# A change to a kernel

A Trainium2 kernel in raw Bass for eight cores. Each change is traced through the code before it is run; then its result is given, and at the end why.

## The inputs

From the reference program:

~~~python
D_MODEL = 1024
BATCH = 8
SEQ = 4096
DEPTH = 1
DEC_BATCH = 2
DEC_SEQ = 16384
PAST_LEN = 128
ATTN_WIDTH = D_MODEL // 2
CONV_WIDTH = D_MODEL - ATTN_WIDTH
HEAD_DIM = 64
N_ATTN_HEADS = ATTN_WIDTH // HEAD_DIM
ATTN_CONFIGS = ((128, 1), (512, 4), (2048, 16))
BLK = 64
CONV_K = 3
D_FF = ((int(math.ceil(8 * D_MODEL / 3)) + 255) // 256) * 256
IN_WIDTH = 3 * ATTN_WIDTH + 3 * CONV_WIDTH
ALPHA = (2.0 * DEPTH) ** 0.25
BETA = (8.0 * DEPTH) ** -0.25
LN_EPS = 1e-5
NEG = -1e30
kernel_name = "hymba_dilated_attn_shortconv_deepnorm_encoder"
def setup_inputs(seed: int = 0) -> dict:
    key = jax.random.key(seed)
    ks = jax.random.split(key, 16)
    f32 = jnp.float32
    nrm = lambda k, s: jax.random.normal(k, s, dtype=f32)
    return {
        "x_prompt": nrm(ks[0], (BATCH, SEQ, D_MODEL)),
        "x_sample": nrm(ks[1], (DEC_BATCH, DEC_SEQ, D_MODEL)),
        "w_in": nrm(ks[2], (D_MODEL, IN_WIDTH)) * D_MODEL ** -0.5,
        "conv_w": nrm(ks[3], (CONV_K, CONV_WIDTH)) * CONV_K ** -0.5,
        "g_attn": 1.0 + 0.02 * nrm(ks[4], (ATTN_WIDTH,)),
        "g_conv": 1.0 + 0.02 * nrm(ks[5], (CONV_WIDTH,)),
        "w_o": nrm(ks[6], (D_MODEL, D_MODEL)) * (D_MODEL ** -0.5) * BETA,
        "ln1_g": 1.0 + 0.02 * nrm(ks[7], (D_MODEL,)),
        "ln1_b": 0.02 * nrm(ks[8], (D_MODEL,)),
        "w_gate": nrm(ks[9], (D_MODEL, D_FF)) * D_MODEL ** -0.5,
        "w_up": nrm(ks[10], (D_MODEL, D_FF)) * D_MODEL ** -0.5,
        "w_down": nrm(ks[11], (D_FF, D_MODEL)) * (D_FF ** -0.5) * BETA,
        "ln2_g": 1.0 + 0.02 * nrm(ks[12], (D_MODEL,)),
        "ln2_b": 0.02 * nrm(ks[13], (D_MODEL,)),
    }
~~~

## The kernel

This version passes the check below. Parts that the changes do not touch are left out, as marked.

~~~python
import math
from contextlib import ExitStack
import numpy as np
import concourse.bass as bass
import concourse.mybir as mybir
from concourse.bass_utils import run_bass_kernel_spmd
F32 = mybir.dt.float32
BF16 = mybir.dt.bfloat16
ALU = mybir.AluOpType
AF = mybir.ActivationFunctionType
D = 1024
DFF = 2816
NF = DFF // 128
NOWN = 8192
WIN = 6144
HALO = 1024
ALPHA = 2.0 ** 0.25
LN_EPS = 1e-5
NEGB = -30000.0
NMB = 117
CFG = (1, 4, 16)
class _Op:
    __slots__ = ("eng", "fn", "deps", "signal", "ordinal", "dma_key", "dma_ord")
    def __init__(self, eng, fn):
        self.eng = eng
        self.fn = fn
        self.deps = []
        self.signal = False
        self.ordinal = 0
        self.dma_key = None
        self.dma_ord = 0
class Prog:
    ENGS = ("tensor", "vector", "scalar", "gpsimd", "sync")
    def __init__(self, nc, es, dma_keys):
# ... lines 35 to 39 left out
        self.esem = {e: es.enter_context(nc.semaphore("pe_" + e)) for e in self.ENGS}
        self.dsem = {k: es.enter_context(nc.semaphore("dq_%d" % i)) for i, k in enumerate(dma_keys)}
# ... lines 42 to 46 left out
        self.nops = 0
    def op(self, eng, fn, reads=(), writes=(), dma=None):
        o = _Op(eng, fn)
        deps = []
        for r in reads:
            w = self.last_w.get(r)
            if w is not None:
                deps.append(w)
        for wk in writes:
            w = self.last_w.get(wk)
            if w is not None:
                deps.append(w)
            deps.extend(self.readers.get(wk, ()))
        if self.barrier_deps[eng]:
            deps.extend(self.barrier_deps[eng])
            self.barrier_deps[eng] = []
        seen = set()
        for d in deps:
            if id(d) in seen:
                continue
            seen.add(id(d))
            if d.dma_key is None and d.eng == "tensor" and eng == "tensor" and dma is None:
                continue
            o.deps.append(d)
            d.signal = True
        if dma is not None:
            o.dma_key = dma
            self.dma_counts[dma] += 1
            o.dma_ord = self.dma_counts[dma]
            o.signal = True
            self.last_dma[dma] = o
        self.pending[eng].append(o)
        self.last_op[eng] = o
        for r in reads:
            self.readers.setdefault(r, []).append(o)
        for wk in writes:
            self.last_w[wk] = o
            self.readers[wk] = []
        self.nops += 1
        return o
    def flush(self, final=False):
# ... lines 88 to 102 left out
        def run(en, eng):
# ... lines 104 to 124 left out
            if final:
                for k, n in self.dma_counts.items():
                    if n and waited.get(("d", k), 0) < 16 * n and en in ("sync",):
                        eng.wait_ge(dsem[k], 16 * n)
        with nc.Block() as block:
            @block.tensor
            def _(e):
                run("tensor", e)
            @block.vector
            def _(e):
                run("vector", e)
            @block.scalar
            def _(e):
                run("scalar", e)
            @block.gpsimd
            def _(e):
                run("gpsimd", e)
            @block.sync
            def _(e):
                run("sync", e)
# ... lines 145 to 148 left out
        for e in self.ENGS:
            self.barrier_deps[e] = list(bar)
def sl(start, n, step=1):
    return slice(start, start + (n - 1) * step + 1, step)
def build_nc(phases=("1a", "1b", "2"), dbg=False):
    SK = "ExternalOutput" if dbg else "Internal"
    nc = bass.Bass("TRN2", target_bir_lowering=False)
    dt = nc.dram_tensor
    xo = dt("xo", [NOWN, D], F32, kind="ExternalInput").ap()
    xh = dt("xh", [2 * HALO, D], F32, kind="ExternalInput").ap()
    mb_d = dt("mb", [128, 2 * NMB], F32, kind="ExternalInput").ap()
    etab_d = dt("etab", [128, 3 * 4 * 512], F32, kind="ExternalInput").ap()
    ident_d = dt("ident", [128, 128], F32, kind="ExternalInput").ap()
    w_in_d = dt("w_in", [D, 3 * D], F32, kind="ExternalInput").ap()
    w_o_d = dt("w_o", [D, D], F32, kind="ExternalInput").ap()
    w_gate_d = dt("w_gate", [D, DFF], F32, kind="ExternalInput").ap()
    w_up_d = dt("w_up", [D, DFF], F32, kind="ExternalInput").ap()
    w_down_d = dt("w_down", [DFF, D], F32, kind="ExternalInput").ap()
    cw_d = dt("cw", [128, 12], F32, kind="ExternalInput").ap()
    gcol_d = dt("gcol", [128, 8], F32, kind="ExternalInput").ap()
    lnp_d = dt("lnp", [128, 4 * D], F32, kind="ExternalInput").ap()
    lncol_d = dt("lncol", [128, 16], F32, kind="ExternalInput").ap()
    yo = dt("yo", [NOWN, D], F32, kind="ExternalOutput").ap()
    qs = dt("qs", [4, 128, NOWN], BF16, kind=SK).ap()
    ks = dt("ks", [4, 128, 2 * WIN], BF16, kind=SK).ap()
    vs = dt("vs", [4, 128, 2 * WIN], BF16, kind=SK).ap()
    ys = dt("ys", [4, 128, NOWN], BF16, kind=SK).ap()
    ats = dt("ats", [4, 128, NOWN], BF16, kind=SK).ap()
    wgu = dt("wgu", [NF, 128, 2 * 8 * 128], BF16, kind=SK).ap()
    dma_keys = (["xt%d" % i for i in range(8)] + ["st%d" % i for i in range(12)] + ["yst0", "yst1", "zero"]
                + ["c_%s" % n for n in ("mb", "et", "id", "cw", "gc", "ln", "win", "wo", "wo2", "wd", "lc")]
                + ["wgu_c%d" % i for i in range(4)]
                + ["ld_q0", "ld_q1", "ld_k0", "ld_k1", "ld_v0", "ld_v1", "at0", "at1"]
                + ["a2_0", "a2_1", "y2_0", "y2_1", "x2_0", "x2_1", "x2_2", "x2_3", "wr0", "wr1", "wr2", "wr3",
                   "o2_0", "o2_1"])
    with ExitStack() as top:
        P = Prog(nc, top, dma_keys)
        identf = top.enter_context(nc.sbuf_tensor("identf", [128, 128], F32))
        identb = top.enter_context(nc.sbuf_tensor("identb", [128, 128], BF16))
        mbt = top.enter_context(nc.sbuf_tensor("mbt", [128, 2 * NMB], F32))
        cwt = top.enter_context(nc.sbuf_tensor("cwt", [128, 12], F32))
        gct = top.enter_context(nc.sbuf_tensor("gct", [128, 8], F32))
        lnc = top.enter_context(nc.sbuf_tensor("lnc", [128, 16], F32))
        def PS(b):
            return ("ps", b)
        P.op("sync", lambda e: e.dma_start(out=identf[:], in_=ident_d), writes=["identf"], dma="c_id")
        P.op("sync", lambda e: e.dma_start(out=mbt[:], in_=mb_d), writes=["mbt"], dma="c_mb")
        P.op("sync", lambda e: e.dma_start(out=cwt[:], in_=cw_d), writes=["cwt"], dma="c_cw")
        P.op("sync", lambda e: e.dma_start(out=gct[:], in_=gcol_d), writes=["gct"], dma="c_gc")
        P.op("sync", lambda e: e.dma_start(out=lnc[:], in_=lncol_d), writes=["lnc"], dma="c_lc")
        P.op("vector", lambda e: e.tensor_copy(out=identb[:], in_=identf[:]), reads=["identf"], writes=["identb"])
        with ExitStack() as s1:
          if "1a" in phases:
            sb = lambda name, shape, dtp: s1.enter_context(nc.sbuf_tensor("a_" + name, shape, dtp))
            ps = [s1.enter_context(nc.psum_tensor("psa%d" % i, [128, 512], F32)) for i in range(8)]
            win = sb("win", [128, 8, 3 * D], BF16)
            xt = [sb("xt%d" % i, [128, D], F32) for i in range(8)]
            xT = [sb("xT%d" % i, [128, 8, 512], BF16) for i in range(2)]
            st = [sb("st%d" % i, [128, 512], BF16) for i in range(12)]
            gcs = [sb("gcs%d" % i, [128, 512], F32) for i in range(2)]
            hb = [sb("hb%d" % i, [128, 4, 514], F32) for i in range(3)]
            gbb = [sb("gbb%d" % i, [128, 4, 512], F32) for i in range(2)]
            ct = sb("ct", [128, 4, 512], F32)
            t0 = sb("t0", [128, 4, 512], F32)
            yst = [sb("yst%d" % i, [128, 4, 512], BF16) for i in range(2)]
            zt = sb("zt", [128, 1024], BF16)
            for cb in (1, 2, 0, 5, 3, 4):
                P.op("gpsimd", (lambda cb: lambda e: e.dma_start(out=win[:, :, cb * 512:(cb + 1) * 512], in_=w_in_d[:, cb * 512:(cb + 1) * 512].rearrange("(k p) n -> p k n", p=128)))(cb),
                     writes=[("win", cb), "win_ser"], dma="c_win")
            for f in range(NF if "nowgu" not in phases else 0):
                for g, wsrc in enumerate((w_gate_d, w_up_d)):
                    src = wsrc[:, f * 128:(f + 1) * 128].rearrange("(k p) n -> p k n", p=128)
                    dst = wgu[f, :, g * 1024:(g + 1) * 1024].rearrange("p (k n) -> p k n", k=8)
                    P.op("gpsimd", (lambda dst, src: lambda e: e.dma_start(out=dst, in_=src))(dst, src),
                         writes=[("wgu_all", (2 * f + g) % 4)], dma="wgu_c%d" % ((2 * f + g) % 4))
            P.op("vector", lambda e: e.memset(zt[:], 0.0), writes=["zt"])
            for hp in range(4):
                for side in (0, WIN - HALO):
                    for dst_t in (ks, vs):
                        P.op("sync", (lambda d_: lambda e: e.dma_start(out=d_, in_=zt[:]))(dst_t[hp, :, side:side + HALO]),
                             reads=["zt"], dma="zero")
            cnt = {"xt": 0, "st": 0, "tpb": 0, "pjb": 0, "gcs": 0, "yst": 0, "alt": 0}
            def evac(dst, src, psb, reads=(), writes=()):
                cnt["alt"] += 1
                if cnt["alt"] % 2:
                    P.op("scalar", lambda e: e.activation(out=dst, in_=src, func=AF.Copy), reads=reads, writes=[PS(psb)] + list(writes))
                else:
                    P.op("vector", lambda e: e.tensor_copy(out=dst, in_=src), reads=reads, writes=[PS(psb)] + list(writes))
            def conv_finalize(c, n, slot_h, slot_g):
                h = hb[slot_h]
                ysl = cnt["yst"] % 2
                cnt["yst"] += 1
                for j in range(4):
                    hk, gk = ("hb", slot_h, j), ("gbb", slot_g, j)
                    P.op("gpsimd", (lambda j: lambda e: e.tensor_scalar(out=ct[:, j, :], in0=h[:, j, 1:513], scalar1=cwt[:, 3 * j + 1:3 * j + 2], scalar2=0.0, op0=ALU.mult, op1=ALU.add))(j),
                         reads=[hk, "cwt"], writes=[("ct", j)])
                    P.op("gpsimd", (lambda j: lambda e: e.tensor_scalar(out=t0[:, j, :], in0=h[:, j, 0:512], scalar1=cwt[:, 3 * j:3 * j + 1], scalar2=0.0, op0=ALU.mult, op1=ALU.add))(j),
                         reads=[hk, ("hbg", slot_h), "cwt"], writes=[("t0", j)])
                    P.op("gpsimd", (lambda j: lambda e: e.tensor_tensor(out=ct[:, j, :], in0=ct[:, j, :], in1=t0[:, j, :], op=ALU.add))(j),
                         reads=[("t0", j)], writes=[("ct", j)])
                    P.op("gpsimd", (lambda j: lambda e: e.tensor_scalar(out=t0[:, j, :], in0=h[:, j, 2:514], scalar1=cwt[:, 3 * j + 2:3 * j + 3], scalar2=0.0, op0=ALU.mult, op1=ALU.add))(j),
                         reads=[hk, ("hbg", slot_h), "cwt"], writes=[("t0", j)])
                    P.op("gpsimd", (lambda j: lambda e: e.tensor_tensor(out=ct[:, j, :], in0=ct[:, j, :], in1=t0[:, j, :], op=ALU.add))(j),
                         reads=[("t0", j)], writes=[("ct", j)])
                    P.op("gpsimd", (lambda j: lambda e: e.tensor_tensor(out=yst[ysl][:, j, :], in0=ct[:, j, :], in1=gbb[slot_g][:, j, :], op=ALU.mult))(j),
                         reads=[("ct", j), gk], writes=[("yst", ysl)])
                g0 = c * 4096 + (n - 2) * 512
                for j in range(4):
                    P.op("sync", (lambda j: lambda e: e.dma_start(out=ys[j, :, g0:g0 + 512], in_=yst[ysl][:, j, :]))(j),
                         reads=[("yst", ysl)], dma="yst%d" % ysl)
            def tile_src(c, n):
                if 2 <= n <= 9:
                    return xo, c * 4096 + (n - 2) * 512
                if n < 2:
                    return xh, n * 512
                return xh, HALO + (n - 10) * 512
            all_tiles = []
            for c in range(2 if "notiles" not in phases else 0):
                tl = list(range(2, 10)) if c == 0 else list(range(12))
                if "fewtiles" in phases:
                    tl = tl[:2]
                if ("c0only" in phases and c == 1) or ("c1only" in phases and c == 0):
                    continue
                all_tiles += [(c, n) for n in tl]
            def xload(ti):
                if ti >= len(all_tiles):
                    return
                c_, n_ = all_tiles[ti]
                src_, r0_ = tile_src(c_, n_)
                for tt in range(4):
                    xs = (ti * 4 + tt) % 8
                    P.op("sync", (lambda xs, rr, src_: lambda e: e.dma_start(out=xt[xs][:], in_=src_[rr:rr + 128, :]))(xs, r0_ + tt * 128, src_),
                         writes=[("xt", xs)], dma="xt%d" % xs)
            xload(0)
            xload(1)
            tile_ctr = [0]
            for c in range(2 if "notiles" not in phases else 0):
                tiles = list(range(2, 10)) if c == 0 else list(range(12))
                if "fewtiles" in phases:
                    tiles = tiles[:2]
                if "c0only" in phases and c == 1:
                    continue
                if "c1only" in phases and c == 0:
                    continue
                prev_h = None
                for n in tiles:
                    own = 2 <= n <= 9
                    if own:
                        src, r0 = xo, c * 4096 + (n - 2) * 512
                    elif n < 2:
                        src, r0 = xh, n * 512
                    else:
                        src, r0 = xh, HALO + (n - 10) * 512
                    xTs = (c * 12 + n) % 2
                    ti = tile_ctr[0]
                    tile_ctr[0] += 1
                    for tt in range(4):
                        xs = (ti * 4 + tt) % 8
                        for kg in range(2):
                            b = cnt["tpb"] % 2
                            cnt["tpb"] += 1
                            for kk in range(4):
                                k = kg * 4 + kk
                                P.op("tensor", (lambda b, kk, xs, k: lambda e: e.transpose(out=ps[b][:, kk * 128:(kk + 1) * 128], in_=xt[xs][:, k * 128:(k + 1) * 128], identity=identf[:]))(b, kk, xs, k),
                                     reads=[("xt", xs), "identf"], writes=[PS(b)])
                            evac(xT[xTs][:, kg * 4:(kg + 1) * 4, tt * 128:(tt + 1) * 128],
                                 ps[b][:, :].rearrange("p (k t) -> p k t", k=4), b, writes=[("xT", xTs, tt, kg)])
                    xload(ti + 2)
                    need_uc = own or (c == 1 and n in (1, 10))
                    groups = []
                    if own:
                        groups += [("q", j) for j in range(4)]
                    groups += [("k", j) for j in range(4)] + [("v", j) for j in range(4)]
                    if need_uc:
                        hs = n % 3
                        gs = n % 2
                    for kind, j in groups:
                        col0 = {"q": 0, "k": 512, "v": 1024}[kind] + j * 128
                        b = 2 + cnt["pjb"] % 6
                        cnt["pjb"] += 1
                        for k in range(8):
                            P.op("tensor", (lambda b, k, col0, xTs: lambda e: e.matmul(ps[b][:, :], lhsT=win[:, k, col0:col0 + 128], rhs=xT[xTs][:, k, :], start=(k == 0), stop=(k == 7)))(b, k, col0, xTs),
                                 reads=[("win", col0 // 512)] + [("xT", xTs, t_, k // 4) for t_ in range(4)], writes=[PS(b)])
                        ss = cnt["st"] % 12
                        cnt["st"] += 1
                        evac(st[ss][:], ps[b][:, :], b, writes=[("st", ss)])
                        if kind == "q":
                            dst = qs[j, :, c * 4096 + (n - 2) * 512: c * 4096 + (n - 1) * 512]
                        elif kind == "k":
                            dst = ks[j, :, c * WIN + n * 512: c * WIN + (n + 1) * 512]
                        else:
                            dst = vs[j, :, c * WIN + n * 512: c * WIN + (n + 1) * 512]
                        P.op("sync", (lambda dst, ss: lambda e: e.dma_start(out=dst, in_=st[ss][:]))(dst, ss),
                             reads=[("st", ss)], dma="st%d" % ss)
                    if need_uc:
                        for j in range(4):
                            bgc = 2 + cnt["pjb"] % 6
                            cnt["pjb"] += 1
                            col0 = 2560 + j * 128
                            for k in range(8):
                                P.op("tensor", (lambda b, k, col0, xTs: lambda e: e.matmul(ps[b][:, :], lhsT=win[:, k, col0:col0 + 128], rhs=xT[xTs][:, k, :], start=(k == 0), stop=(k == 7)))(bgc, k, col0, xTs),
                                     reads=[("win", col0 // 512)] + [("xT", xTs, t_, k // 4) for t_ in range(4)], writes=[PS(bgc)])
                            gsl = cnt["gcs"] % 2
                            cnt["gcs"] += 1
                            P.op("scalar", (lambda gsl, b: lambda e: e.activation(out=gcs[gsl][:], in_=ps[b][:, :], func=AF.Copy))(gsl, bgc),
                                 writes=[PS(bgc), ("gcs", gsl)])
                            bu = 2 + cnt["pjb"] % 6
                            cnt["pjb"] += 1
                            col0 = 1536 + j * 128
                            for k in range(8):
                                P.op("tensor", (lambda b, k, col0, xTs: lambda e: e.matmul(ps[b][:, :], lhsT=win[:, k, col0:col0 + 128], rhs=xT[xTs][:, k, :], start=(k == 0), stop=(k == 7)))(bu, k, col0, xTs),
                                     reads=[("win", col0 // 512)] + [("xT", xTs, t_, k // 4) for t_ in range(4)], writes=[PS(bu)])
                            P.op("vector", (lambda hs, j, b, gsl: lambda e: e.tensor_tensor(out=hb[hs][:, j, 1:513], in0=ps[b][:, :], in1=gcs[gsl][:], op=ALU.mult))(hs, j, bu, gsl),
                                 reads=[("gcs", gsl)], writes=[PS(bu), ("hb", hs, j)])
                            if own:
                                bg = 2 + cnt["pjb"] % 6
                                cnt["pjb"] += 1
                                col0 = 2048 + j * 128
                                for k in range(8):
                                    P.op("tensor", (lambda b, k, col0, xTs: lambda e: e.matmul(ps[b][:, :], lhsT=win[:, k, col0:col0 + 128], rhs=xT[xTs][:, k, :], start=(k == 0), stop=(k == 7)))(bg, k, col0, xTs),
                                         reads=[("win", col0 // 512)] + [("xT", xTs, t_, k // 4) for t_ in range(4)], writes=[PS(bg)])
                                P.op("scalar", (lambda gs, j, b: lambda e: e.activation(out=gbb[gs][:, j, :], in_=ps[b][:, :], func=AF.Copy))(gs, j, bg),
                                     writes=[PS(bg), ("gbb", gs, j)])
                        hkeys = [("hb", hs, j) for j in range(4)]
                        if prev_h is not None and prev_h[0] == n - 1:
                            ph = prev_h[1]
                            P.op("vector", (lambda hs, ph: lambda e: e.tensor_copy(out=hb[hs][:, :, 0:1], in_=hb[ph][:, :, 512:513]))(hs, ph),
                                 reads=[("hb", ph, j) for j in range(4)], writes=[("hbg", hs)])
                            P.op("vector", (lambda hs, ph: lambda e: e.tensor_copy(out=hb[ph][:, :, 513:514], in_=hb[hs][:, :, 1:2]))(hs, ph),
                                 reads=hkeys, writes=[("hbg", ph)])
                            if 2 <= n - 1 <= 9:
                                conv_finalize(c, n - 1, ph, (n - 1) % 2)
                        else:
                            P.op("vector", (lambda hs: lambda e: e.memset(hb[hs][:, :, 0:1], 0.0))(hs), writes=[("hbg", hs)])
                        prev_h = (n, hs)
                        if c == 0 and n == 9:
                            P.op("vector", (lambda hs: lambda e: e.memset(hb[hs][:, :, 513:514], 0.0))(hs), writes=[("hbg", hs)])
                            conv_finalize(c, 9, hs, 9 % 2)
            P.flush()
        with ExitStack() as s2:
          if "1b" in phases:
            sb = lambda name, shape, dtp: s2.enter_context(nc.sbuf_tensor("b_" + name, shape, dtp))
            ps = [None] * 8
            for i in (0, 1, 4, 5, 6, 7):
                ps[i] = s2.enter_context(nc.psum_tensor("psb%d" % i, [128, 512], F32))
            psb16 = {i: s2.enter_context(nc.psum_tensor("psh%d" % i, [128, 1024], BF16)) for i in (2, 3)}
            et = sb("et", [128, 3 * 4, 2, 256], BF16)
            Qp = [sb("Qp%d" % i, [128, 2, 4096], BF16) for i in range(2)]
            Kp = [sb("Kp%d" % i, [128, WIN], BF16) for i in range(2)]
            Vp = [sb("Vp%d" % i, [128, WIN], BF16) for i in range(2)]
            acc = [sb("acc%d" % i, [128, 4096], F32) for i in range(2)]
            rec = sb("rec", [128, 1024], F32)
            At = [sb("At%d" % i, [128, 4096], BF16) for i in range(2)]
            PT = [sb("PT%d" % i, [128, 2, 256], BF16) for i in range(8)]
# ... lines 403 to 416 left out
            for c in range(1 if bsmall else 2):
                for hp in range(1 if bsmall else 4):
# ... lines 419 to 421 left out
                    for di, d in enumerate(CFG):
                        Q = 512 if d < 16 else 256
# ... lines 424 to 509 left out
            SKEW = 4
# ... lines 511 to 516 left out
        with ExitStack() as s3:
          if "2" in phases:
            sb = lambda name, shape, dtp: s3.enter_context(nc.sbuf_tensor("c_" + name, shape, dtp))
            ps = [s3.enter_context(nc.psum_tensor("psc%d" % i, [128, 512], F32)) for i in range(8)]
            wd = sb("wd", [128, NF, D], BF16)
            wo = sb("wo", [128, 8, D], BF16)
# ... lines 523 to 555 left out
            def defer(n, fn):
                deferred.append([n, fn])
            def tick():
                for it_ in deferred:
                    it_[0] -= 1
                due = [it_ for it_ in deferred if it_[0] <= 0]
                for it_ in due:
                    deferred.remove(it_)
                    it_[1]()
            def layernorm(src, dst, gi, eps, src_keys, dst_key, gb_eng, si, apply_gb=True, pre=None, post=None, delay=0):
                st_, mv_, sc_ = stats[si], mv[si], sc[si]
                kk = lambda n: (n, si)
                def stage_a():
                    if pre is not None:
                        pre()
                    for hh in range(2):
                        P.op("vector", (lambda hh: lambda e: e.bn_stats(out=st_[:, hh, :], in_=src[:, hh * 512:(hh + 1) * 512]))(hh),
                             reads=src_keys, writes=[kk("stats%d" % hh)])
                    P.op("vector", lambda e: e.bn_aggr(out=mv_[:], in_=st_[:].rearrange("p a s -> p (a s)")), reads=[kk("stats0"), kk("stats1")], writes=[kk("mv")])
                    P.op("vector", lambda e: e.tensor_scalar(out=sc_[:, 0:1], in0=mv_[:, 1:2], scalar1=eps, scalar2=None, op0=ALU.add), reads=[kk("mv")], writes=[kk("sc0")])
                def stage_b():
                    P.op("scalar", lambda e: e.activation(out=sc_[:, 1:2], in_=sc_[:, 0:1], func=AF.Sqrt), reads=[kk("sc0")], writes=[kk("sc1")])
# ... lines 578 to 595 left out
            NB = NOWN // 512 if "p2small" not in phases else 2
            x1T_keys = [("x1T", tt) for tt in range(4)]
            def front_start(tb):
                g0, bs = tb * 512, tb % 2
                for j in range(4):
                    P.op("sync", (lambda j, bs, g0: lambda e: e.dma_start(out=A2[bs][:, j, :], in_=ats[j, :, g0:g0 + 512]))(j, bs, g0), writes=[("A2", bs)], dma="a2_%d" % bs)
                    P.op("sync", (lambda j, bs, g0: lambda e: e.dma_start(out=Y2[bs][:, j, :], in_=ys[j, :, g0:g0 + 512]))(j, bs, g0), writes=[("Y2", bs)], dma="y2_%d" % bs)
                x2_load(tb, 0)
                x2_load(tb, 1)
            def front_sq(tb):
                bs = tb % 2
                P.op("scalar", (lambda bs: lambda e: e.activation(out=sq[:, 0:4, :], in_=A2[bs][:], func=AF.Square))(bs), reads=[("A2", bs)], writes=["sqA"])
                P.op("gpsimd", (lambda bs: lambda e: e.tensor_tensor(out=sq[:, 4:8, :], in0=Y2[bs][:], in1=Y2[bs][:], op=ALU.mult))(bs), reads=[("Y2", bs)], writes=["sqB"])
            def front_ssq(tb):
                for tt in range(4):
                    for ab in range(2):
                        for j in range(4):
                            P.op("tensor", (lambda tt, ab, j: lambda e: e.matmul(ps[3][:, tt * 2 + ab:tt * 2 + ab + 1], lhsT=sq[:, ab * 4 + j, tt * 128:(tt + 1) * 128], rhs=ones[:, 0:1], start=(j == 0), stop=(j == 3)))(tt, ab, j),
                                 reads=["sqA" if ab == 0 else "sqB", "ones"], writes=[PS(3)])
                P.op("vector", lambda e: e.tensor_scalar(out=rs[:], in0=ps[3][:, 0:8], scalar1=ALPHA * ALPHA / 512.0, scalar2=LN_EPS * ALPHA * ALPHA, op0=ALU.mult, op1=ALU.add), writes=[PS(3), "rs"])
                P.op("scalar", lambda e: e.activation(out=rs[:], in_=rs[:], func=AF.Sqrt), writes=["rs"])
                P.op("vector", lambda e: e.reciprocal(out=rs[:], in_=rs[:]), writes=["rs"])
            def x2_load(tb, tt):
                xs = (tb * 4 + tt) % 3
                g = tb * 512 + tt * 128
                P.op("sync", (lambda xs, g: lambda e: e.dma_start(out=x2[xs][:], in_=xo[g:g + 128, :]))(xs, g), writes=[("x2", xs)], dma="x2_%d" % xs)
# ... lines 622 to 660 left out
            def wload(gidx):
                if gidx >= NB * NF:
                    return
                ws, f = gidx % 4, gidx % NF
                P.op("sync", (lambda ws, f: lambda e: e.dma_start(out=wr[ws][:].rearrange("p g k n -> p (g k n)"), in_=wgu[f, :, :]))(ws, f), writes=[("wr", ws)], dma="wr%d" % ws)
# ... lines 666 to 696 left out
            def down_ln(tb, tt):
                g = tb * 512 + tt * 128
                os_ = cnt["ob"] % 2
                cnt["ob"] += 1
                def store():
                    P.op("sync", (lambda os_, g: lambda e: e.dma_start(out=yo[g:g + 128, :], in_=ob[os_][:]))(os_, g), reads=[("ob", os_)], dma="o2_%d" % os_)
                layernorm(zb2[:], ob[os_][:], 2, LN_EPS, [("zb2", 0), ("zb2", 1)], ("ob", os_), "gpsimd", 1, post=store, delay=0)
# ... lines 704 to 729 left out
        P.flush(final=True)
    return nc
def _etab():
    slopes = np.array([2.0 ** (-8.0 * (h + 1) / 8) for h in range(8)], dtype=np.float64)
    a = np.arange(128)[:, None]
    b = np.arange(256)[None, :]
    band = ((b - a) >= 0) & ((b - a) <= 128)
    dist = np.abs(b - a - 64).astype(np.float64)
    out = np.zeros((128, 3, 4, 2, 256), dtype=np.float32)
    for di, d in enumerate(CFG):
        for hp in range(4):
            for h2 in range(2):
                out[:, di, hp, h2, :] = np.where(band, np.exp(-slopes[2 * hp + h2] * d * dist), 0.0)
    return np.ascontiguousarray(out.reshape(128, -1))
def _maskbias(valid):
    mb = np.zeros((128, 2 * NMB), dtype=np.float32)
    a = np.arange(128)
    for c in range(2):
        col = c * NMB
        for d, (k00, ntile) in zip(CFG, ((960, 33), (192, 9), (0, 3))):
            for r in range(d):
                for j in range(ntile):
                    w = (k00 + 128 * j + a) * d + r
                    mb[:, col] = np.where(valid[c][w], 0.0, NEGB)
                    col += 1
        assert col == (c + 1) * NMB
    return mb
_NC_CACHE = {}
def kernel(x_prompt, x_sample, w_in, conv_w, g_attn, g_conv, w_o, ln1_g, ln1_b, w_gate, w_up, w_down, ln2_g, ln2_b):
    f32 = lambda a: np.ascontiguousarray(np.asarray(a, dtype=np.float32))
    x_prompt, x_sample = f32(x_prompt), f32(x_sample)
    S2 = x_sample.shape[1]
    etab = _etab()
    ident = np.eye(128, dtype=np.float32)
    cw = f32(np.asarray(conv_w).reshape(3, 4, 128).transpose(2, 1, 0).reshape(128, 12))
    gcol = f32(np.concatenate([np.asarray(g_attn), np.asarray(g_conv)]).reshape(8, 128).T)
    lnp = f32(np.broadcast_to(np.stack([np.asarray(ln1_g), np.asarray(ln1_b), np.asarray(ln2_g), np.asarray(ln2_b)]).reshape(1, 4 * D), (128, 4 * D)))
    lncol = f32(np.concatenate([np.asarray(ln1_g).reshape(8, 128), np.asarray(ln1_b).reshape(8, 128)], axis=0).T)
    shared = {"lncol": lncol, "etab": etab, "ident": ident, "w_in": f32(w_in), "w_o": f32(w_o), "w_gate": f32(w_gate), "w_up": f32(w_up),
              "w_down": f32(w_down), "cw": cw, "gcol": gcol, "lnp": lnp}
    in_maps = []
    for c in range(8):
        s, qd = c // 4, c % 4
        own0 = 4096 * qd
        xo = np.concatenate([x_prompt[c], x_sample[s, own0:own0 + 4096]], axis=0)
        xh = np.zeros((2 * HALO, D), dtype=np.float32)
        valid = np.zeros((2, WIN), dtype=bool)
        valid[0, HALO:HALO + 4096] = True
        valid[1, HALO:HALO + 4096] = True
        if own0 - HALO >= 0:
            xh[0:HALO] = x_sample[s, own0 - HALO:own0]
            valid[1, 0:HALO] = True
        if own0 + 4096 + HALO <= S2:
            xh[HALO:] = x_sample[s, own0 + 4096:own0 + 4096 + HALO]
            valid[1, HALO + 4096:] = True
        m = dict(shared)
        m.update({"xo": np.ascontiguousarray(xo), "xh": xh, "mb": _maskbias(valid)})
        in_maps.append(m)
    if "nc" not in _NC_CACHE:
        _NC_CACHE["nc"] = build_nc()
    res = run_bass_kernel_spmd(_NC_CACHE["nc"], in_maps, core_ids=list(range(8)))
    y_prompt = np.empty_like(x_prompt)
    y_sample = np.empty_like(x_sample)
    for c in range(8):
        yo = np.asarray(res.results[c]["yo"], dtype=np.float32)
        y_prompt[c] = yo[0:4096]
        s, qd = c // 4, c % 4
# ... lines 797 to 799 left out
~~~

## The check

Each version is built for the chip and then run in the instruction-level simulator with its race detector on. The run must end, and the outputs must be finite and agree with the reference within bounds. A version can fail by a data race, a semaphore race, a deadlock, NaN or inf, wrong values, a read of memory that it has not written, or a refusal by the build. The simulator fills memory that was never written with NaN and refuses most reads of bytes that still belong to an earlier tile.

## Change 1, to the kernel above

~~~diff
--- before.py
+++ after.py
@@ -155,14 +155,13 @@
     nc = bass.Bass("TRN2", target_bir_lowering=False)
     dt = nc.dram_tensor
     xo = dt("xo", [NOWN, D], F32, kind="ExternalInput").ap()
-    xh = dt("xh", [2 * HALO, D], F32, kind="ExternalInput").ap()
     mb_d = dt("mb", [128, 2 * NMB], F32, kind="ExternalInput").ap()
     etab_d = dt("etab", [128, 3 * 4 * 512], F32, kind="ExternalInput").ap()
     ident_d = dt("ident", [128, 128], F32, kind="ExternalInput").ap()
-    w_in_d = dt("w_in", [D, 3 * D], F32, kind="ExternalInput").ap()
+    w_in_d = dt("w_in", [6, 128, 8 * 512], F32, kind="ExternalInput").ap()
+    xt_d = dt("xt", [20, 128, 8 * 512], F32, kind="ExternalInput").ap()
+    w_gu_d = dt("w_gu", [NF, 128, 2 * 8 * 128], F32, kind="ExternalInput").ap()
     w_o_d = dt("w_o", [D, D], F32, kind="ExternalInput").ap()
-    w_gate_d = dt("w_gate", [D, DFF], F32, kind="ExternalInput").ap()
-    w_up_d = dt("w_up", [D, DFF], F32, kind="ExternalInput").ap()
     w_down_d = dt("w_down", [DFF, D], F32, kind="ExternalInput").ap()
     cw_d = dt("cw", [128, 12], F32, kind="ExternalInput").ap()
     gcol_d = dt("gcol", [128, 8], F32, kind="ExternalInput").ap()
@@ -175,8 +174,8 @@
     ys = dt("ys", [4, 128, NOWN], BF16, kind=SK).ap()
     ats = dt("ats", [4, 128, NOWN], BF16, kind=SK).ap()
     wgu = dt("wgu", [NF, 128, 2 * 8 * 128], BF16, kind=SK).ap()
-    dma_keys = (["xt%d" % i for i in range(8)] + ["st%d" % i for i in range(12)] + ["yst0", "yst1", "zero"]
-                + ["c_%s" % n for n in ("mb", "et", "id", "cw", "gc", "ln", "win", "wo", "wo2", "wd", "lc")]
+    dma_keys = (["xt%d" % i for i in range(3)] + ["c_win%d" % i for i in range(6)] + ["st%d" % i for i in range(12)] + ["yst0", "yst1", "zero"]
+                + ["c_%s" % n for n in ("mb", "et", "id", "cw", "gc", "ln", "wo", "wo2", "wd", "lc")]
                 + ["wgu_c%d" % i for i in range(4)]
                 + ["ld_q0", "ld_q1", "ld_k0", "ld_k1", "ld_v0", "ld_v1", "at0", "at1"]
                 + ["a2_0", "a2_1", "y2_0", "y2_1", "x2_0", "x2_1", "x2_2", "x2_3", "wr0", "wr1", "wr2", "wr3",
@@ -198,13 +197,13 @@
         P.op("sync", lambda e: e.dma_start(out=lnc[:], in_=lncol_d), writes=["lnc"], dma="c_lc")
         P.op("vector", lambda e: e.tensor_copy(out=identb[:], in_=identf[:]), reads=["identf"], writes=["identb"])
         with ExitStack() as s1:
-          if "1a" in phases:
             sb = lambda name, shape, dtp: s1.enter_context(nc.sbuf_tensor("a_" + name, shape, dtp))
             ps = [s1.enter_context(nc.psum_tensor("psa%d" % i, [128, 512], F32)) for i in range(8)]
-            win = sb("win", [128, 8, 3 * D], BF16)
-            xt = [sb("xt%d" % i, [128, D], F32) for i in range(8)]
-            xT = [sb("xT%d" % i, [128, 8, 512], BF16) for i in range(2)]
-            st = [sb("st%d" % i, [128, 512], BF16) for i in range(12)]
+            win = sb("win", [128, 6, 8, 512], BF16)
+            NXT = 3
+            xT = [sb("xT%d" % i, [128, 8, 512], BF16) for i in range(NXT)]
+            NST = 12
+            st = [sb("st%d" % i, [128, 512], BF16) for i in range(NST)]
             gcs = [sb("gcs%d" % i, [128, 512], F32) for i in range(2)]
             hb = [sb("hb%d" % i, [128, 4, 514], F32) for i in range(3)]
             gbb = [sb("gbb%d" % i, [128, 4, 512], F32) for i in range(2)]
@@ -212,28 +211,43 @@
             t0 = sb("t0", [128, 4, 512], F32)
             yst = [sb("yst%d" % i, [128, 4, 512], BF16) for i in range(2)]
             zt = sb("zt", [128, 1024], BF16)
-            for cb in (1, 2, 0, 5, 3, 4):
-                P.op("gpsimd", (lambda cb: lambda e: e.dma_start(out=win[:, :, cb * 512:(cb + 1) * 512], in_=w_in_d[:, cb * 512:(cb + 1) * 512].rearrange("(k p) n -> p k n", p=128)))(cb),
-                     writes=[("win", cb), "win_ser"], dma="c_win")
-            for f in range(NF if "nowgu" not in phases else 0):
-                for g, wsrc in enumerate((w_gate_d, w_up_d)):
-                    src = wsrc[:, f * 128:(f + 1) * 128].rearrange("(k p) n -> p k n", p=128)
-                    dst = wgu[f, :, g * 1024:(g + 1) * 1024].rearrange("p (k n) -> p k n", k=8)
-                    P.op("gpsimd", (lambda dst, src: lambda e: e.dma_start(out=dst, in_=src))(dst, src),
-                         writes=[("wgu_all", (2 * f + g) % 4)], dma="wgu_c%d" % ((2 * f + g) % 4))
+            all_tiles = [(0, n) for n in range(2, 10)] + [(1, n) for n in range(12)]
+            def wload_in(cb):
+                P.op("gpsimd", lambda e: e.dma_start(out=win[:, cb, :, :].rearrange("p k n -> p (k n)"), in_=w_in_d[cb]), writes=[("win", cb)], dma="c_win%d" % cb)
+            def xload(ti):
+                if ti < len(all_tiles):
+                    xs = ti % NXT
+                    P.op("gpsimd", lambda e: e.dma_start(out=xT[xs][:].rearrange("p k t -> p (k t)"), in_=xt_d[ti]), writes=[("xT", xs)], dma="xt%d" % xs)
+            def wgu_cast(f):
+                if f < NF:
+                    P.op("gpsimd", lambda e: e.dma_start(out=wgu[f], in_=w_gu_d[f]), writes=[("wgu", f)], dma="wgu_c%d" % (f % 4))
+            wload_in(1)
+            xload(0)
+            for cb in (2, 0):
+                wload_in(cb)
+            xload(1)
+            for cb in (5, 3, 4):
+                wload_in(cb)
+            xload(2)
             P.op("vector", lambda e: e.memset(zt[:], 0.0), writes=["zt"])
             for hp in range(4):
                 for side in (0, WIN - HALO):
                     for dst_t in (ks, vs):
-                        P.op("sync", (lambda d_: lambda e: e.dma_start(out=d_, in_=zt[:]))(dst_t[hp, :, side:side + HALO]),
-                             reads=["zt"], dma="zero")
-            cnt = {"xt": 0, "st": 0, "tpb": 0, "pjb": 0, "gcs": 0, "yst": 0, "alt": 0}
-            def evac(dst, src, psb, reads=(), writes=()):
+                        P.op("sync", (lambda d_: lambda e: e.dma_start(out=d_, in_=zt[:]))(dst_t[hp, :, side:side + HALO]), reads=["zt"], dma="zero")
+            cnt = {"st": 0, "pjb": 0, "gcs": 0, "yst": 0, "alt": 0}
+            def evac(dst, src, psb, writes):
                 cnt["alt"] += 1
                 if cnt["alt"] % 2:
-                    P.op("scalar", lambda e: e.activation(out=dst, in_=src, func=AF.Copy), reads=reads, writes=[PS(psb)] + list(writes))
+                    P.op("scalar", lambda e: e.activation(out=dst, in_=src, func=AF.Copy), writes=[PS(psb)] + writes)
                 else:
-                    P.op("vector", lambda e: e.tensor_copy(out=dst, in_=src), reads=reads, writes=[PS(psb)] + list(writes))
+                    P.op("vector", lambda e: e.tensor_copy(out=dst, in_=src), writes=[PS(psb)] + writes)
+            def proj(cb, j, xs):
+                b = cnt["pjb"] % 8
+                cnt["pjb"] += 1
+                for k in range(8):
+                    P.op("tensor", (lambda k: lambda e: e.matmul(ps[b][:, :], lhsT=win[:, cb, k, j * 128:(j + 1) * 128], rhs=xT[xs][:, k, :], start=(k == 0), stop=(k == 7)))(k),
+                         reads=[("win", cb), ("xT", xs)], writes=[PS(b)])
+                return b
             def conv_finalize(c, n, slot_h, slot_g):
                 h = hb[slot_h]
                 ysl = cnt["yst"] % 2
@@ -256,134 +270,56 @@
                 for j in range(4):
                     P.op("sync", (lambda j: lambda e: e.dma_start(out=ys[j, :, g0:g0 + 512], in_=yst[ysl][:, j, :]))(j),
                          reads=[("yst", ysl)], dma="yst%d" % ysl)
-            def tile_src(c, n):
-                if 2 <= n <= 9:
-                    return xo, c * 4096 + (n - 2) * 512
-                if n < 2:
-                    return xh, n * 512
-                return xh, HALO + (n - 10) * 512
-            all_tiles = []
-            for c in range(2 if "notiles" not in phases else 0):
-                tl = list(range(2, 10)) if c == 0 else list(range(12))
-                if "fewtiles" in phases:
-                    tl = tl[:2]
-                if ("c0only" in phases and c == 1) or ("c1only" in phases and c == 0):
-                    continue
-                all_tiles += [(c, n) for n in tl]
-            def xload(ti):
-                if ti >= len(all_tiles):
-                    return
-                c_, n_ = all_tiles[ti]
-                src_, r0_ = tile_src(c_, n_)
-                for tt in range(4):
-                    xs = (ti * 4 + tt) % 8
-                    P.op("sync", (lambda xs, rr, src_: lambda e: e.dma_start(out=xt[xs][:], in_=src_[rr:rr + 128, :]))(xs, r0_ + tt * 128, src_),
-                         writes=[("xt", xs)], dma="xt%d" % xs)
-            xload(0)
-            xload(1)
-            tile_ctr = [0]
-            for c in range(2 if "notiles" not in phases else 0):
-                tiles = list(range(2, 10)) if c == 0 else list(range(12))
-                if "fewtiles" in phases:
-                    tiles = tiles[:2]
-                if "c0only" in phases and c == 1:
-                    continue
-                if "c1only" in phases and c == 0:
-                    continue
-                prev_h = None
-                for n in tiles:
-                    own = 2 <= n <= 9
-                    if own:
-                        src, r0 = xo, c * 4096 + (n - 2) * 512
-                    elif n < 2:
-                        src, r0 = xh, n * 512
-                    else:
-                        src, r0 = xh, HALO + (n - 10) * 512
-                    xTs = (c * 12 + n) % 2
-                    ti = tile_ctr[0]
-                    tile_ctr[0] += 1
-                    for tt in range(4):
-                        xs = (ti * 4 + tt) % 8
-                        for kg in range(2):
-                            b = cnt["tpb"] % 2
-                            cnt["tpb"] += 1
-                            for kk in range(4):
-                                k = kg * 4 + kk
-                                P.op("tensor", (lambda b, kk, xs, k: lambda e: e.transpose(out=ps[b][:, kk * 128:(kk + 1) * 128], in_=xt[xs][:, k * 128:(k + 1) * 128], identity=identf[:]))(b, kk, xs, k),
-                                     reads=[("xt", xs), "identf"], writes=[PS(b)])
-                            evac(xT[xTs][:, kg * 4:(kg + 1) * 4, tt * 128:(tt + 1) * 128],
-                                 ps[b][:, :].rearrange("p (k t) -> p k t", k=4), b, writes=[("xT", xTs, tt, kg)])
-                    xload(ti + 2)
-                    need_uc = own or (c == 1 and n in (1, 10))
-                    groups = []
-                    if own:
-                        groups += [("q", j) for j in range(4)]
-                    groups += [("k", j) for j in range(4)] + [("v", j) for j in range(4)]
-                    if need_uc:
-                        hs = n % 3
-                        gs = n % 2
-                    for kind, j in groups:
-                        col0 = {"q": 0, "k": 512, "v": 1024}[kind] + j * 128
-                        b = 2 + cnt["pjb"] % 6
-                        cnt["pjb"] += 1
-                        for k in range(8):
-                            P.op("tensor", (lambda b, k, col0, xTs: lambda e: e.matmul(ps[b][:, :], lhsT=win[:, k, col0:col0 + 128], rhs=xT[xTs][:, k, :], start=(k == 0), stop=(k == 7)))(b, k, col0, xTs),
-                                 reads=[("win", col0 // 512)] + [("xT", xTs, t_, k // 4) for t_ in range(4)], writes=[PS(b)])
-                        ss = cnt["st"] % 12
+            def store_st(dst, ss):
+                P.op("sync", lambda e: e.dma_start(out=dst, in_=st[ss][:]), reads=[("st", ss)], dma="st%d" % ss)
+            def tile(ti, c, n, prev_h):
+                own = 2 <= n <= 9
+                edge = c == 1 and n in (1, 10)
+                xs = ti % NXT
+                for kind, cb in (("k", 1), ("v", 2)) + ((("q", 0),) if own else ()):
+                    for j in range(4):
+                        b = proj(cb, j, xs)
+                        ss = cnt["st"] % NST
                         cnt["st"] += 1
-                        evac(st[ss][:], ps[b][:, :], b, writes=[("st", ss)])
+                        evac(st[ss][:], ps[b][:, :], b, [("st", ss)])
                         if kind == "q":
                             dst = qs[j, :, c * 4096 + (n - 2) * 512: c * 4096 + (n - 1) * 512]
-                        elif kind == "k":
-                            dst = ks[j, :, c * WIN + n * 512: c * WIN + (n + 1) * 512]
                         else:
-                            dst = vs[j, :, c * WIN + n * 512: c * WIN + (n + 1) * 512]
-                        P.op("sync", (lambda dst, ss: lambda e: e.dma_start(out=dst, in_=st[ss][:]))(dst, ss),
-                             reads=[("st", ss)], dma="st%d" % ss)
-                    if need_uc:
-                        for j in range(4):
-                            bgc = 2 + cnt["pjb"] % 6
-                            cnt["pjb"] += 1
-                            col0 = 2560 + j * 128
-                            for k in range(8):
-                                P.op("tensor", (lambda b, k, col0, xTs: lambda e: e.matmul(ps[b][:, :], lhsT=win[:, k, col0:col0 + 128], rhs=xT[xTs][:, k, :], start=(k == 0), stop=(k == 7)))(bgc, k, col0, xTs),
-                                     reads=[("win", col0 // 512)] + [("xT", xTs, t_, k // 4) for t_ in range(4)], writes=[PS(bgc)])
-                            gsl = cnt["gcs"] % 2
-                            cnt["gcs"] += 1
-                            P.op("scalar", (lambda gsl, b: lambda e: e.activation(out=gcs[gsl][:], in_=ps[b][:, :], func=AF.Copy))(gsl, bgc),
-                                 writes=[PS(bgc), ("gcs", gsl)])
-                            bu = 2 + cnt["pjb"] % 6
-                            cnt["pjb"] += 1
-                            col0 = 1536 + j * 128
-                            for k in range(8):
-                                P.op("tensor", (lambda b, k, col0, xTs: lambda e: e.matmul(ps[b][:, :], lhsT=win[:, k, col0:col0 + 128], rhs=xT[xTs][:, k, :], start=(k == 0), stop=(k == 7)))(bu, k, col0, xTs),
-                                     reads=[("win", col0 // 512)] + [("xT", xTs, t_, k // 4) for t_ in range(4)], writes=[PS(bu)])
-                            P.op("vector", (lambda hs, j, b, gsl: lambda e: e.tensor_tensor(out=hb[hs][:, j, 1:513], in0=ps[b][:, :], in1=gcs[gsl][:], op=ALU.mult))(hs, j, bu, gsl),
-                                 reads=[("gcs", gsl)], writes=[PS(bu), ("hb", hs, j)])
-                            if own:
-                                bg = 2 + cnt["pjb"] % 6
-                                cnt["pjb"] += 1
-                                col0 = 2048 + j * 128
-                                for k in range(8):
-                                    P.op("tensor", (lambda b, k, col0, xTs: lambda e: e.matmul(ps[b][:, :], lhsT=win[:, k, col0:col0 + 128], rhs=xT[xTs][:, k, :], start=(k == 0), stop=(k == 7)))(bg, k, col0, xTs),
-                                         reads=[("win", col0 // 512)] + [("xT", xTs, t_, k // 4) for t_ in range(4)], writes=[PS(bg)])
-                                P.op("scalar", (lambda gs, j, b: lambda e: e.activation(out=gbb[gs][:, j, :], in_=ps[b][:, :], func=AF.Copy))(gs, j, bg),
-                                     writes=[PS(bg), ("gbb", gs, j)])
-                        hkeys = [("hb", hs, j) for j in range(4)]
-                        if prev_h is not None and prev_h[0] == n - 1:
-                            ph = prev_h[1]
-                            P.op("vector", (lambda hs, ph: lambda e: e.tensor_copy(out=hb[hs][:, :, 0:1], in_=hb[ph][:, :, 512:513]))(hs, ph),
-                                 reads=[("hb", ph, j) for j in range(4)], writes=[("hbg", hs)])
-                            P.op("vector", (lambda hs, ph: lambda e: e.tensor_copy(out=hb[ph][:, :, 513:514], in_=hb[hs][:, :, 1:2]))(hs, ph),
-                                 reads=hkeys, writes=[("hbg", ph)])
-                            if 2 <= n - 1 <= 9:
-                                conv_finalize(c, n - 1, ph, (n - 1) % 2)
-                        else:
-                            P.op("vector", (lambda hs: lambda e: e.memset(hb[hs][:, :, 0:1], 0.0))(hs), writes=[("hbg", hs)])
-                        prev_h = (n, hs)
-                        if c == 0 and n == 9:
-                            P.op("vector", (lambda hs: lambda e: e.memset(hb[hs][:, :, 513:514], 0.0))(hs), writes=[("hbg", hs)])
-                            conv_finalize(c, 9, hs, 9 % 2)
+                            dst = {"k": ks, "v": vs}[kind][j, :, c * WIN + n * 512: c * WIN + (n + 1) * 512]
+                        store_st(dst, ss)
+                if own or edge:
+                    hs, gs = n % 3, n % 2
+                    for j in range(4):
+                        b = proj(5, j, xs)
+                        gsl = cnt["gcs"] % 2
+                        cnt["gcs"] += 1
+                        P.op("scalar", (lambda gsl, b: lambda e: e.activation(out=gcs[gsl][:], in_=ps[b][:, :], func=AF.Copy))(gsl, b), writes=[PS(b), ("gcs", gsl)])
+                        b = proj(3, j, xs)
+                        P.op("vector", (lambda j, b, gsl: lambda e: e.tensor_tensor(out=hb[hs][:, j, 1:513], in0=ps[b][:, :], in1=gcs[gsl][:], op=ALU.mult))(j, b, gsl),
+                             reads=[("gcs", gsl)], writes=[PS(b), ("hb", hs, j)])
+                        if own:
+                            b = proj(4, j, xs)
+                            P.op("scalar", (lambda j, b: lambda e: e.activation(out=gbb[gs][:, j, :], in_=ps[b][:, :], func=AF.Copy))(j, b), writes=[PS(b), ("gbb", gs, j)])
+                    hkeys = [("hb", hs, j) for j in range(4)]
+                    if prev_h is not None:
+                        ph = prev_h
+                        P.op("vector", lambda e: e.tensor_copy(out=hb[hs][:, :, 0:1], in_=hb[ph][:, :, 512:513]), reads=[("hb", ph, j) for j in range(4)], writes=[("hbg", hs)])
+                        P.op("vector", lambda e: e.tensor_copy(out=hb[ph][:, :, 513:514], in_=hb[hs][:, :, 1:2]), reads=hkeys, writes=[("hbg", ph)])
+                        if 2 <= n - 1 <= 9:
+                            conv_finalize(c, n - 1, ph, (n - 1) % 2)
+                    else:
+                        P.op("vector", lambda e: e.memset(hb[hs][:, :, 0:1], 0.0), writes=[("hbg", hs)])
+                    if c == 0 and n == 9:
+                        P.op("vector", lambda e: e.memset(hb[hs][:, :, 513:514], 0.0), writes=[("hbg", hs)])
+                        conv_finalize(c, 9, hs, 9 % 2)
+                xload(ti + NXT)
+                if ti >= 2:
+                    wgu_cast(2 * (ti - 2))
+                    wgu_cast(2 * (ti - 2) + 1)
+                return hs if own or edge else None
+            prev_h = None
+            for ti, (c, n) in enumerate(all_tiles):
+                prev_h = tile(ti, c, n, None if ti == 8 else prev_h)
             P.flush()
         with ExitStack() as s2:
           if "1b" in phases:
@@ -765,7 +701,8 @@
     gcol = f32(np.concatenate([np.asarray(g_attn), np.asarray(g_conv)]).reshape(8, 128).T)
     lnp = f32(np.broadcast_to(np.stack([np.asarray(ln1_g), np.asarray(ln1_b), np.asarray(ln2_g), np.asarray(ln2_b)]).reshape(1, 4 * D), (128, 4 * D)))
     lncol = f32(np.concatenate([np.asarray(ln1_g).reshape(8, 128), np.asarray(ln1_b).reshape(8, 128)], axis=0).T)
-    shared = {"lncol": lncol, "etab": etab, "ident": ident, "w_in": f32(w_in), "w_o": f32(w_o), "w_gate": f32(w_gate), "w_up": f32(w_up),
+    shared = {"lncol": lncol, "etab": etab, "ident": ident, "w_in": f32(np.asarray(w_in).reshape(8, 128, 6, 512).transpose(2, 1, 0, 3).reshape(6, 128, 4096)), "w_o": f32(w_o),
+              "w_gu": f32(np.stack([np.asarray(w_gate).reshape(8, 128, NF, 128), np.asarray(w_up).reshape(8, 128, NF, 128)]).transpose(3, 2, 0, 1, 4).reshape(NF, 128, 2048)),
               "w_down": f32(w_down), "cw": cw, "gcol": gcol, "lnp": lnp}
     in_maps = []
     for c in range(8):
@@ -783,7 +720,9 @@
             xh[HALO:] = x_sample[s, own0 + 4096:own0 + 4096 + HALO]
             valid[1, HALO + 4096:] = True
         m = dict(shared)
-        m.update({"xo": np.ascontiguousarray(xo), "xh": xh, "mb": _maskbias(valid)})
+        xt = np.concatenate([xo[0:4096], xh[0:HALO], xo[4096:], xh[HALO:]], axis=0)
+        xt = xt.reshape(20, 512, 8, 128).transpose(0, 3, 2, 1).reshape(20, 128, 4096)
+        m.update({"xo": np.ascontiguousarray(xo), "xt": np.ascontiguousarray(xt), "mb": _maskbias(valid)})
         in_maps.append(m)
     if "nc" not in _NC_CACHE:
         _NC_CACHE["nc"] = build_nc()
~~~

### Trace

1. The diff, hunk by hunk.
 - DRAM inputs: `xh`, `w_gate_d`, `w_up_d` go. `w_in_d` becomes [6,128,4096]. `xt_d` [20,128,4096] and `w_gu_d` [22,128,2048] are new.
 - Keys: `xt0..7` become `xt0..2`, and `c_win` becomes `c_win0..5`.
 - Phase 1a: the `"1a"` guard goes. `win` becomes [128,6,8,512], the f32 `xt` tiles go, and `xT` has 3 slots.
 - Loads: `wload_in`, `xload` and `wgu_cast` all run on gpsimd. `win_ser` and `wgu_all` go.
 - `evac` and `proj`: projections rotate over 8 PSUM banks instead of 6 plus 2 for transposes.
 - Tile loop: the PE transposes go, the order becomes k, v, q, and `prev_h` becomes a slot or None.
 - Host: `w_in`, `w_gu` and `xt` are packed with numpy.

2. Names and layout of the source. With the guard gone, the body stands at 12 columns under a `with` at 8, so it parses. Do printed lines still use a removed name? `xh`, `w_gate_d`, `w_up_d`, `c_win` and `xt3` do not occur in the printed later phases; `wload` reads `wgu`, and `front_start` and `x2_load` read `ats`, `ys` and `xo`. `phase2_setup_rest` and others are partly left out. `cnt` must be set anew for phase 2, since `cnt["ob"]` is in neither version of the 1a dictionary. No printed line fails.

3. Late binding. The ops run at `flush`, so each lambda must hold fixed values. `wload_in(cb)`, `xload(ti)` with its local `xs`, `wgu_cast(f)` and `store_st(dst, ss)` each close over one call's variables. In `proj`, `b`, `cb`, `j`, `xs` belong to the call and `k` is bound. In `tile`, `hs`, `gs`, `ph` are set once per call; `j`, `b`, `gsl` change and are passed in. `ps` is rebound in the later phases, but `P.flush()` of 1a comes before that. All hold.

4. Host layout of x. The concatenation is 4096 + 1024 + 4096 + 1024 = 10240 = 20*512 rows. Tiles 0..7 are c=0, n=2..9; 8 and 9 are c=1, n=0,1; 10..17 are n=2..9; 18 and 19 are n=10,11. That is the order of `all_tiles`. `reshape(20,512,8,128)` has axes (tile,t,k,p), and `transpose(0,3,2,1)` gives (tile,p,k,t), flat 8*512. It lands in `xT[xs]` as "p k t", so `xT[p,k,t]` is x[t, 128k+p], what the transposes gave.

5. Weights. `w_in.reshape(8,128,6,512)` has axes (k,p,cb,n), transposed to (cb,p,k,n). The old columns 0, 512, 1024, 1536, 2048, 2560 are cb 0..5, and the code uses k=1, v=2, q=0, gc=5, u=3, g=4: the same. For `w_gu`, the stack is (g,k,p,f,n) and `transpose(3,2,0,1,4)` gives (f,p,g,k,n). The old destination was `wgu[f, p, g*1024 + k*128 + n]`, which agrees. 22*128 = 2816.
 Casts: ti=2 gives f=0,1; ti=7 gives 10,11; ti=12 gives 20,21; ti=13 asks for 22 and is stopped by `f < NF`. Every block is written.

6. Legality of the new DMAs. f32 to bf16 is a cast; the Trainium skill's DMA page ties casting to GpSimd, and all three loads are issued there. Both sides have 128 partitions or rows, with contiguous rows of 4096 or 2048 elements, so the descriptor count is small. `win[:, cb, :, :]` is contiguous per partition and merges. The DRAM name "xt" does not collide with "a_xT0".
 Space: the f32 tiles free 32 KiB per partition, the third `xT` adds 8 KiB, `win` stays 48 KiB. Semaphores: 9 keys removed, 9 added.

7. Can tile ti+3 overwrite `xT` while it is read? `xload(ti + NXT)` comes after all `proj` calls of tile ti and writes `("xT", xs)`, so its deps are the previous load and every matmul in `readers`. For ti=0, xload(3) goes to slot 0 and waits for tile 0's last matmul on `tensor`. For ti=16, it loads tile 19 into slot 1; ti=17 asks for 20 and does nothing. Each matmul reads `("xT", xs)`, so it waits for the load's full count 16*ord; two loads on one `xt` key are never in flight together. Closed by the `readers` deps.
 For `win`, each of six keys has one DMA, with wait value 16. `win_ser` existed because one semaphore had intermediate waits; with a semaphore each the need is gone.

8. The `wgu_c` semaphores. Before, `("wgu_all", i)` made each DMA wait for the previous one on that semaphore. Now f=0 and f=4 both use `wgu_c0` and their keys `("wgu", 0)` and `("wgu", 4)` share nothing, so both can be in flight. The Trainium skill's DMA page warns that an intermediate count then proves nothing. Does any wait take an intermediate value? No op names `("wgu", f)` again, and `wload` declares only `("wr", ws)`. What waits is the phase barrier, whose construction is left out; `last_dma` records the last one per key. For `wgu_c0` (f = 0,4,8,12,16,20) that is ord 6 and value 96; for `wgu_c2` (2,6,10,14,18) it is 80. Such a value needs all increments, so it cannot be met by a partial set. The `zero` key already has 16 unordered DMAs waited for only in this way. Destinations are disjoint blocks. No ambiguity follows from printed lines.

9. PSUM banks. `b = pjb % 8`. A k/v/q tile takes 12 banks, then 12 for the conv part: 24 per own tile. Bank 0's second group starts at the ninth `proj`; its first matmul has `last_w[PS(0)]` = the evac, which writes `PS(psb)`, so it waits. The evac depends on the k=7 matmul. Each group uses start at k=0 and one open group per bank, so clearing `has_written` harms no other. PE and evac never share a bank at one time.

10. Staging. `st` has 12 slots; an evac into slot ss depends on the store recorded as reader of `("st", ss)`. Stores to one `st` key are therefore ordered. Non-own tiles use 8 and rotation stays consistent. `gcs`: the activation writing slot gsl waits for the vector reader two j earlier.

11. Conv edges. c=0, n=2: prev None, column 0 is memset. n=3: ph=2, both edge columns copied, conv(2). n=9: conv(8), then memset of column 513 and conv(9). ti=8 passes None and returns None; n=1 (edge) gets the memset in slot 1. n=2 takes ph=1, with no conv since n-1=1. n=10: hs=1, ph=0, conv(9). n=11 returns None. The old test `prev_h[0] == n - 1` selects the same cases. `hb`, `hbg` and `gbb` keys are unchanged, and every column 0..513 read by conv is written.

12. Deadlock. Gpsimd now interleaves conv, x loads and casts. Every dep points to an op created earlier, and each queue follows creation order. xload(3) waits on tile 0's matmuls, which need only xload(0) and `win`, issued earlier. No cycle can form.

13. Weighing. No fault is found. The riskiest new access is the reload of `xT[xs]` by gpsimd, closed by the `readers` deps on `("xT", xs)`. The next is the unordered `wgu_c` pairs, closed by waiting only for the final count; the unseen barrier lines are the remaining doubt. The forecast is a pass.

Verdict before the run: it passes the check (chance of passing: 87 in 100).

### Result

The version passed the check. It also gave the right result on a Trainium2 chip.

## Why change 1 passed

A near version read memory that it had not written, or went out of bounds:

~~~text
RuntimeError: Attempt to read data for sbuf tensor a_hb2 (id: 32) accessed memory that's uninitialized
~~~

From that version to this one:

~~~diff
--- before.py
+++ after.py
@@ -273,11 +273,8 @@
             def store_st(dst, ss):
                 P.op("sync", lambda e: e.dma_start(out=dst, in_=st[ss][:]), reads=[("st", ss)], dma="st%d" % ss)
-            prev_h = None
-            for ti, (c, n) in enumerate(all_tiles):
+            def tile(ti, c, n, prev_h):
                 own = 2 <= n <= 9
                 edge = c == 1 and n in (1, 10)
                 xs = ti % NXT
-                if ti == 8:
-                    prev_h = None
                 for kind, cb in (("k", 1), ("v", 2)) + ((("q", 0),) if own else ()):
                     for j in range(4):
@@ -313,5 +310,4 @@
                     else:
                         P.op("vector", lambda e: e.memset(hb[hs][:, :, 0:1], 0.0), writes=[("hbg", hs)])
-                    prev_h = hs
                     if c == 0 and n == 9:
                         P.op("vector", lambda e: e.memset(hb[hs][:, :, 513:514], 0.0), writes=[("hbg", hs)])
@@ -321,4 +317,8 @@
                     wgu_cast(2 * (ti - 2))
                     wgu_cast(2 * (ti - 2) + 1)
+                return hs if own or edge else None
+            prev_h = None
+            for ti, (c, n) in enumerate(all_tiles):
+                prev_h = tile(ti, c, n, None if ti == 8 else prev_h)
             P.flush()
         with ExitStack() as s2:
~~~

The easiest place to break is late binding. `P.op` stores a lambda, and `fn` is called only at `P.flush()`. In `tile`, several lambdas leave names free, among them the `hb[hs]` multiply (only `j, b, gsl` are bound), both edge copies with `hs` and `ph`, the memsets, and the `gbb[gs]` activation. `def tile(ti, c, n, prev_h):` gives each tile its own `hs`, `gs` and `ph`, so the lambdas still see that tile's values at flush.

The near version ran the same body as a plain `for` loop in `build_nc`. There all those lambdas share one `hs`. The last tile to set it is `(1, 10)`, so `hs` is 1 and `ph` is 0 for every one of them at flush. All products then go to `hb[1]`. `conv_finalize`, however, fixes `h = hb[slot_h]` when called, and for c=0, n=2 the slot is 2. It therefore reads `a_hb2`, which nothing has written: this is the tensor in the message. The declared keys, `("hb", hs, j)`, are computed at once and stay correct, so the dependency tracking cannot show the mismatch. The message names only the tensor; that this conv read is the first is likely. The rule comes from the code and Python's closures. The old kernel was protected by binding `hs`, `ph` and `gs` as lambda arguments.

The trace in hindsight. The forecast was right. Step 3 decided it: it notes that `hs`, `gs`, `ph` are set once per call while `j`, `b`, `gsl` are passed in, which is exactly what the near version lacked. Step 6 says "9 keys removed, 9 added"; `xt0` to `xt2` stand in both lists, so six are removed (`xt3` to `xt7`, `c_win`) and six added (`c_win0` to `c_win5`). Step 12 says tile 0's matmuls "need only xload(0) and `win`"; from the ninth `proj` on they also wait for the scalar or vector op that last evacuated their bank, as step 9 says, but none of those ops waits on gpsimd, so no cycle forms. Step 2 names `phase2_setup_rest`, which no printed line contains. Step 8 rested on the left-out barrier lines, and step 2 on left-out phase 2 lines; the pass, with the right result on the chip, settles both doubts for this version.

To carry over. When a loop body whose lambdas run later at a flush is rewritten, check for each free name whether it belongs to one call or to the shared scope. Compare it with values fixed early, such as dependency keys and `h = hb[slot_h]`.
